# A change to a kernel

A Trainium2 kernel in raw Bass. Each change is traced through the code before it is run; then its result is given, and at the end why.

## The inputs

From the reference program:

~~~python
D_MODEL = 1024
BATCH = 1
SEQ = 256
DEPTH = 2
N_A = DEPTH // 2
N_B = DEPTH - N_A
GLA_HEADS = 4
GLA_QK = D_MODEL // 2
GLA_V = D_MODEL
GLA_HEAD_K = GLA_QK // GLA_HEADS
GLA_HEAD_V = GLA_V // GLA_HEADS
GATE_RANK = 16
GATE_TAU = 16.0
GLA_CHUNK = 64
GLA_IN = 2 * GLA_QK + 2 * GLA_V + GATE_RANK
SB_HEADS = 16
SB_HEAD_DIM = D_MODEL // SB_HEADS
BLOCK_Q = 128
D_FF = 4 * D_MODEL
DEEPNORM_ALPHA = (2.0 * DEPTH) ** 0.25
DEEPNORM_BETA = (8.0 * DEPTH) ** -0.25
LN_EPS = 1e-5
RMS_EPS = 1e-6
HEAD_DIM = 64
N_FOX_HEADS = D_MODEL // (2 * HEAD_DIM)
N_RET_HEADS = D_MODEL // (2 * HEAD_DIM)
FOX_WIDTH = N_FOX_HEADS * HEAD_DIM
RET_WIDTH = N_RET_HEADS * HEAD_DIM
MIX_WIDTH = FOX_WIDTH + RET_WIDTH
D_FF_2 = -(-8 * D_MODEL // (3 * 128)) * 128
CONV_WIDTH = 3
PLE_DIM = 256
Q_BLOCK = 128
RET_CHUNK = 128
ROPE_BASE = 10000.0
NORM_EPS = 1e-6
GN_EPS = 1e-5
IN_SIZES = (FOX_WIDTH, FOX_WIDTH, FOX_WIDTH, N_FOX_HEADS, RET_WIDTH, RET_WIDTH, RET_WIDTH, RET_WIDTH)
def setup_inputs(seed=0):
    out = dict(first_inputs(seed))
    for name, value in second_inputs(seed + 1).items():
        if name != "x":
            out[name + "_2"] = value
    return out
def setup_inputs(seed=0):
    import zlib
    import numpy as np
    out = dict(_drawn_inputs(seed))
    spreads = {}
    factors = {'gla_b_a': 4.48,
     'gla_norm_g': 8.0,
     'forget_bias_2': 25.52,
     'conv_b_2': 8.0,
     'ple_norm_w_2': 5.037}
    for name, (base, spread) in spreads.items():
        noise = np.random.default_rng([zlib.crc32(name.encode()), seed]).standard_normal(out[name].shape)
        drawn = base * np.exp(spread * noise) if base else spread * noise
        out[name] = __import__('jax').numpy.asarray(drawn.astype(out[name].dtype))
    for name, factor in factors.items():
        out[name] = (out[name] * factor).astype(out[name].dtype)
    return out
~~~

## The kernel

This version passes the check below. Parts that the changes do not touch are left out, as marked.

~~~python
import concourse.bass as bass
from concourse import mybir
from contextlib import ExitStack
import numpy as np
S = 256
D = 1024
NT = D // 128
FF = 4096
FF2 = 2816
DEPTH = 2
CW = 2048
N_UP = FF // 256
N_FF = FF2 // 256
FT = FF2 // 128
# ... lines 15 to 17 left out
GLA_H, SB_H, FOX_H, RET_H = 4, 16, 8, 8
GLA_SCALE = 128 ** -0.5
C_GLA_IN = 0
C_GLA_O = C_GLA_IN + 12
C_MLP = [C_GLA_O + 4, 0]
C_SB_IN = C_MLP[0] + 2 * N_UP
C_SB_O = C_SB_IN + 12
C_MLP[1] = C_SB_O + 4
# ... lines 26 to 29 left out
C_FFN = [c + 18 for c in C_IN]
# ... lines 31 to 33 left out
RAW, SPLIT = 6, 3
AHEAD = 2
FREE = dict(gla_in=0, mlp0=12, sb_in=12 + N_UP, mlp1=24 + N_UP, in0=24 + 2 * N_UP, in1=38 + 2 * N_UP)
ZERO = dict(ffn0=0, ffn1=1)
H_OF = {1: 0, 7: 4, 11: 6}
PV = dict(ln_g=0, ln_b=32, b_a=64, gla_g=68, attn_w=70, ffn_w=86, ple_w=102, fin_w=118, conv_w=126,
          conv_b=126 + 6 * FT)
NPV = 126 + 8 * FT
# ... lines 42 to 48 stand in the diff
        def sb(name, shape, dt=f32):
            return ctx.enter_context(nc.sbuf_tensor(name, shape, dt))
        def sem(name):
            return ctx.enter_context(nc.semaphore(name))
        raw = sb("raw", [128, RAW, CW])
        whi = sb("whi", [128, SPLIT, CW], f32r)
        wlo = sb("wlo", [128, SPLIT, CW], f32r)
        hT = sb("hT", [128, NT, S])
        xs = sb("xs", [128, NT, 2, S], f32r)
        xhi, xlo = xs[:, :, 0, :], xs[:, :, 1, :]
        y = sb("y", [128, NT, S])
        sq = sb("sq", [128, NT, S])
        qT = sb("qT", [128, NT, S])
        kT = sb("kT", [128, NT, S])
        v = sb("v", [128, 2, D])
        gT = sb("gT", [128, NT, S])
# ... lines 65 to 82 left out
        ident, blk, tri, neg, perm = (const(n, 128) for n in ("ident", "blk", "tri", "neg", "perm"))
# ... lines 84 to 88 left out
        yf, sqf, qf, kf, gf, hf = (flat(t) for t in (y, sq, qT, kT, gT, hT))
# ... lines 90 to 94 left out
        def pair(t, j):
            return t[:, 2 * j:2 * j + 2, :]
        def two(ap):
            return ap.rearrange("p (t s) -> p t s", t=2)
        acc = ctx.enter_context(nc.psum_tensor("acc", [128, NT, S], f32))
        ring = ctx.enter_context(nc.psum_tensor("ring", [128, 4, 512], f32))
        def bank(i):
            return ring[:, i, :]
        def acc_bank(i):
            return acc[:, 2 * i:2 * i + 2, :].rearrange("p t s -> p (t s)")
        def in_bank(j):
            return j if j < 4 else j % 2
        raw_in = [sem(f"raw_in{i}") for i in range(RAW)]
        hi_made, lo_made = sem("hi_made"), sem("lo_made")
        chunk_used = sem("chunk_used")
        gemm_free = sem("gemm_free")
        const_in, x_in, par_in, dec_in, p_in = (sem(n) for n in ("const_in", "x_in", "par_in", "dec_in", "p_in"))
        out_made, out_in = sem("out_made"), sem("out_in")
        acc_zero, acc_done, out_done = sem("acc_zero"), sem("acc_done"), sem("out_done")
        xh_made, x_made, h_made = sem("xh_made"), sem("x_made"), sem("h_made")
        y_made, mean_done, yc_made = sem("y_made"), sem("mean_done"), sem("yc_made")
        sq_made, var_done, rs_made = (sem(n) for n in ("sq_made", "var_done", "rs_made"))
        hid_cross, hid_sq, hid_hi, hid_lo = (sem(n) for n in ("hid_cross", "hid_sq", "hid_hi", "hid_lo"))
        a_cross, a_sum, g_cross, g_sum = (sem(n) for n in ("a_cross", "a_sum", "g_cross", "g_sum"))
        a_copied, conv_step, conv_made, gelu_made = (sem(n) for n in ("a_copied", "conv_step", "conv_made", "gelu_made"))
        prod_made, prod_hi, prod_lo = sem("prod_made"), sem("prod_hi"), sem("prod_lo")
        p_hi, p_lo, sig_made = sem("p_hi"), sem("p_lo"), sem("sig_made")
        wf_made, r_col_done, r_col_copied = sem("wf_made"), sem("r_col_done"), sem("r_col_copied")
        silu_made, sq_summed = sem("silu_made"), sem("sq_summed")
        z_scaled, gelu_scaled = sem("z_scaled"), sem("gelu_scaled")
        xt_in, gb_in = sem("xt_in"), sem("gb_in")
        ln_acc, ln_mean, ln_rs, ln_h, ln_T = (sem("ln_" + n) for n in ("acc", "mean", "rs", "h", "T"))
        dve_own, act_own, pool_own = sem("dve_own"), sem("act_own"), sem("pool_own")
        (a1_done, a1_copied, gate_done, g_ln, g_cum, g_exp, g_kend, g_dec, g_attd, g_attc, g_attm, g_ktd, g_ktc,
# ... lines 129 to 135 stand in the diff
            sem("ret_" + n) for n in ("rot", "rdy", "s", "m", "o", "c", "mean", "yc", "sq", "var", "rs"))
        def tok(t, half):
            return slice(t * D + half * 512, t * D + half * 512 + 512)
        def ln_bank(n, t, half):
            return acc_bank(2 * t + half) if n % 2 else bank(2 * t + half)
        def turn_bank(n, t, half):
            return bank(2 * t + half) if n % 2 else acc_bank(2 * t + half)
        def four(ap):
# ... lines 144 to 149 stand in the diff
            def mark(self, ins):
                self.n += 1
                ins.then_inc(self.s, 1)
                return self.n
            def need(self, n):
                self.eng.wait_ge(self.s, n)
            def sync(self, ins):
                self.need(self.mark(ins))
        block = ctx.enter_context(nc.Block())
        @block.sync
        def _(sp):
            sp.dma_start(hT[:, :, :], xT).then_inc(x_in, 16)
            for c in range(RAW):
                sp.dma_start(raw[:, c, :], wstream[c]).then_inc(raw_in[c], 16)
            with sp.Fori(1, N_CHUNKS // RAW) as m:
                for j in range(RAW):
                    sp.wait_ge(lo_made, m * RAW + (j + 1 - RAW))
                    sp.dma_start(raw[:, j, :], wstream[m * RAW + j]).then_inc(raw_in[j], 16)
            for c in range(N_CHUNKS // RAW * RAW, N_CHUNKS):
                sp.wait_ge(lo_made, c + 1 - RAW)
                sp.dma_start(raw[:, c % RAW, :], wstream[c]).then_inc(raw_in[c % RAW], 16)
            for j in range(4):
                sp.wait_ge(out_made, j + 1)
                sp.dma_start(out[:, 2 * j:2 * j + 2, :], pair(y, j)).then_inc(out_in, 16)
            sp.wait_ge(out_in, 4 * 16)
# ... lines 175 to 178 left out
        def split_hi(act, c, m=0, per=RAW):
# ... lines 180 to 184 left out
            act.copy(whi[:, c % SPLIT, :], raw[:, c % RAW, :]).then_inc(hi_made, 1)
        def split_lo(dve, c, m=0, per=RAW):
            if c >= N_CHUNKS:
                return
            dve.wait_ge(hi_made, m * per + (c + 1))
            if c >= SPLIT:
                dve.wait_ge(chunk_used, m * per + (c - SPLIT + 1))
            dve.tensor_tensor(wlo[:, c % SPLIT, :], raw[:, c % RAW, :], whi[:, c % SPLIT, :].bitcast(f32),
                              ALU.subtract).then_inc(lo_made, 1)
        @block.tensor
        def _(pe):
# ... lines 196 to 199 left out
            def gemm(c, b, x_need=None, tokens_out=False, m=0, x_turned=False):
# ... lines 201 to 203 left out
                if x_need is not None:
                    for k in range(NT):
                        if x_turned and k % 4 == 0:
                            pe.wait_ge(x_made, 4 * x_need + 3 + k // 4)
                        if not x_turned and k % 2 == 0:
                            pe.wait_ge(x_made, 4 * x_need + k // 2 + 1)
# ... lines 210 to 224 left out
            def wide_gemm(c, b, x_need=None, mc=0, x_turned=False):
                pe.wait_ge(lo_made, mc + (c + 1))
                wh, wl = whi[:, c % SPLIT, :], wlo[:, c % SPLIT, :]
                order = ([(k, t) for k in range(NT) for t in range(2)] if x_need is not None else
                         [(k, t) for t in range(2) for k in range(NT)])
                for k, t in order:
                    if x_need is not None and t == 0:
                        if x_turned and k % 4 == 0:
                            pe.wait_ge(x_made, 4 * x_need + 3 + k // 4)
                        if not x_turned and k % 2 == 0:
                            pe.wait_ge(x_made, 4 * x_need + k // 2 + 1)
                    w = slice(k * 256 + t * 128, k * 256 + t * 128 + 128)
                    pe.matmul(bank(b + t)[:, 0:256], wl[:, w], xhi[:, k, :], start=k == 0, stop=False,
                              skip_group_check=True)
# ... lines 239 to 257 left out
            def last_two(n, a, b, src):
# ... lines 259 to 262 left out
                for half in range(2):
                    rows_half(n, cb, 0, half, *xb, False, True).then_inc(ln_acc, 1)
                for half in range(2):
                    mm = rows_half(n, ca, 1, half, *xa, False, False)
                mm.then_inc(chunk_used, 1)
                rows_half(n, cb, 1, 0, *xb, False, True).then_inc(ln_acc, 1)
                turn(n, 0, src)
# ... lines 270 to 284 stand in the diff
                pe.wait_ge(lo_made, c0 + 3)
                pe.wait_ge(x_made, 4 * X + 3)
                end = last_two(n, (c0 + 2, *x_of(2)), (c0 + 3, *x_of(3)), hf)
                next(end)
                pe.wait_ge(lo_made, c0 + 4)
                pe.wait_ge(x_made, 4 * X + 4)
                for _ in end:
                    pass
            def down(c, s, mc=0, last=False):
                pe.wait_ge(lo_made, mc + (c + 1))
                for k in range(2):
                    for t in range(NT):
                        w = slice(k * D + t * 128, k * D + t * 128 + 128)
                        mm = three(acc[:, t, :], whi[:, c % SPLIT, w], wlo[:, c % SPLIT, w], hhi[:, s, k, :],
                                   hlo[:, s, k, :], False, False, skip_group_check=True)
# ... lines 300 to 311 left out
            def ple_projection(c, L):
                pe.wait_ge(lo_made, c + 1)
                pe.wait_ge(p_lo, L + 1)
                for j in range(4):
                    pe.wait_ge(y_made, 4 * (2 + 3 * L) + j + 1)
                    for k in range(2):
                        for t in (2 * j, 2 * j + 1):
                            w = slice(k * D + t * 128, k * D + t * 128 + 128)
                            mm = three(acc[:, t, :], whi[:, c % SPLIT, w], wlo[:, c % SPLIT, w], hhi[:, 2, k, :],
                                       hlo[:, 2, k, :], k == 0 and t % 2 == 0, k == 1, skip_group_check=True)
                mm.then_inc(chunk_used, 1)
            def product_by_rows(c0, X, before_high, after_first):
                for j in range(4):
                    c = c0 + j
                    pe.wait_ge(lo_made, c + 1)
                    pe.wait_ge(x_made, 4 * X + j + 1)
                    for half in range(2):
                        if j == 0 and half and before_high is not None:
                            pe.wait_ge(*before_high)
                        for k in range(2):
                            for t in range(4 * half, 4 * half + 4):
                                w = slice(k * D + t * 128, k * D + t * 128 + 128)
                                mm = three(bank(t // 2)[:, (t % 2) * 256:(t % 2) * 256 + 256], whi[:, c % SPLIT, w],
                                           wlo[:, c % SPLIT, w], xhi[:, 2 * j + k, :], xlo[:, 2 * j + k, :],
                                           j == 0 and k == 0 and t % 2 == 0, j == 3 and k == 1, skip_group_check=True)
                                if j == 3 and k == 1 and t % 2 and t < NT - 1:
                                    mm.then_inc(out_done, 1)
# ... lines 339 to 352 stand in the diff
                    return hhi[:, i % 3, :, :], hlo[:, i % 3, :, :]
                def step(i, m=0):
                    cu = c0 + 2 * i - 1
                    if i > 1:
                        pe.wait_ge(gemm_free, m * 6 + (free + i - 1))
                    wide_gemm(cu, 2 * (i % 2), mc=m * 12)
                    if i == N_UP - 1:
# ... lines 360 to 362 left out
                    for t in range(2):
                        for half in range(2):
                            mm = rows_half(m1, cu + 1, t, half, *hid(i - 1), i == 1, False)
                    mm.then_inc(chunk_used, 1)
                wide_gemm(c0, 0, x_need, x_turned=True)
# ... lines 368 to 374 left out
                pe.wait_ge(lo_made, c0 + 2 * N_UP - 1)
# ... lines 376 to 378 left out
                pe.wait_ge(lo_made, c0 + 2 * N_UP)
                for _ in end:
                    pass
            def ffn(L, x_need):
                c0, b = C_FFN[L], N_FF * L
# ... lines 384 to 401 left out
            def score_pair(b0, b1, t, l, r):
                even, odd = slice(0, 64), slice(64, 128)
                pe.matmul(b0[:, 0:256], l[even, t, 0:128], r[even, t, :], start=True, stop=False, skip_group_check=True)
                pe.matmul(b1[:, 0:256], l[odd, t, 0:128], r[odd, t, :], start=True, stop=False, skip_group_check=True)
                m0 = pe.matmul(b0[:, 256:384], l[even, t, 128:256], r[even, t, 128:256], start=False, stop=False,
                               skip_group_check=True)
                m1 = pe.matmul(b1[:, 256:384], l[odd, t, 128:256], r[odd, t, 128:256], start=False, stop=False,
                               skip_group_check=True)
                return m0, m1
            def value_pair(t, col, W0, W1):
                o0, o1 = acc[0:64, t, :], acc[64:128, t, :]
                pe.matmul(o0, v[:, 0, col:col + 64], W0[:, 0:256], start=True, stop=False, skip_group_check=True)
                pe.matmul(o1, v[:, 0, col + 64:col + 128], W1[:, 0:256], start=True, stop=False, skip_group_check=True)
                pe.matmul(o0[:, 128:256], v[:, 1, col:col + 64], W0[:, 256:384], start=False, stop=True,
                          skip_group_check=True)
                return pe.matmul(o1[:, 128:256], v[:, 1, col + 64:col + 128], W1[:, 256:384], start=False, stop=True,
                                 skip_group_check=True)
# ... lines 419 to 460 left out
            def variance(h):
                pe.wait_ge(g_sq, h + 1)
                if h >= 2:
                    pe.wait_ge(g_rs, h - 1)
                for e in range(2):
                    mm = pe.matmul(bank(2 + h % 2)[:, 0:256], ones, kT[:, 2 * h + e, :],
                                   start=(e == 0), stop=(e == 1))
                mm.then_inc(g_var, 1)
            for h in range(GLA_H):
                for e in range(2):
                    ec = h * 256 + e * 128
                    for t in range(2):
                        pe.matmul(acc[:, 2 * h + e, t * 128:t * 128 + 128], v[:, t, ec:ec + 128],
                                  attm[:, t, h * 128:h * 128 + 128], start=True, stop=False, skip_group_check=True)
                        for n in (2 * t, 2 * t + 1):
                            if n:
                                sc = (n - 1) * 1024 + ec
                                mm = pe.matmul(acc[:, 2 * h + e, n * 64:n * 64 + 64], misc[:, sc:sc + 128],
                                               qT[:, h, n * 64:n * 64 + 64], start=False, stop=True,
                                               skip_group_check=True)
                mm.then_inc(g_od, 1)
# ... lines 482 to 511 stand in the diff
                def forget_logits():
                    if L == 0:
                        pe.wait_ge(wf_made, 1)
                    for k in range(NT):
                        mm = pe.matmul(acc[0:FOX_H, 0, :], wf_sb[:, L, k, :], hT[:, k, :], start=(k == 0),
                                       stop=(k == NT - 1))
                    mm.then_inc(f_log, 1)
                def scale_column():
                    pe.wait_ge(rs_made, 3 * L + 1)
                    for t in range(2):
                        mm = pe.matmul(acc[:, 4, t:t + 1], rs1[:, t * 128:t * 128 + 128], ident[:, 0:1],
                                       start=(t == 0), stop=True, skip_group_check=True)
                    mm.then_inc(r_col_done, 1)
                def rotate(n):
                    pe.wait_ge(gemm_free, FREE[f"in{L}"] + 8 + 2 * n)
# ... lines 527 to 534 left out
                def fox_scores(p):
                    done = FOX_H * L
                    if p == 0:
                        pe.wait_ge(f_cum, L + 1)
                        pe.wait_ge(gemm_free, FREE[f"in{L}"] + 4)
                    else:
                        pe.wait_ge(f_tc, done + 2 * p)
                    for part in range(4):
                        for h in (2 * p, 2 * p + 1):
                            b, q, k, nc_h = bank(2 + h % 2), qT[head(h), p, :], kT[head(h), p, :], y[0:FOX_H, h, :]
                            if part == 0:
                                pe.matmul(b[:, 0:128], q[:, 0:128], k[:, 0:128], start=True, stop=False,
                                          skip_group_check=True)
                            elif part == 1:
                                pe.matmul(b[:, 128:384], q[:, 128:256], k, start=False, stop=False,
                                          skip_group_check=True)
                            elif part == 2:
                                pe.matmul(b[:, 0:128], ones[0:FOX_H, :], nc_h[:, 0:128], start=False, stop=False,
                                          skip_group_check=True)
                            else:
                                pe.matmul(b[:, 128:384], ones[0:FOX_H, :], nc_h, start=False, stop=True,
                                          skip_group_check=True).then_inc(f_z, 1)
# ... lines 557 to 563 left out
                def fox_values(p):
                    if p == 0:
                        pe.wait_ge(gemm_free, FREE[f"in{L}"] + 6)
                    pe.wait_ge(f_tc, FOX_H * L + 2 * p + 2)
                    value_pair(p, p * 128, sqf[:, 768:1152], sqf[:, 1152:1536]).then_inc(f_o, 2)
                for j in range(14):
                    if j >= 4:
                        pe.wait_ge(gemm_free, FREE[f"in{L}"] + (j - 3 if j < 6 else j - 1))
# ... lines 572 to 584 left out
                for i in range(RET_H // 2 + 1):
                    if i < RET_H // 2:
# ... lines 587 to 589 left out
                        if i == 1:
                            pe.wait_ge(gemm_free, FREE[f"in{L}"] + 14)
                        if i >= 2:
                            pe.wait_ge(r_m, RET_H * L + 2 * i - 2)
                        m0, m1 = score_pair(bank((2 + 2 * i) % 4), bank((3 + 2 * i) % 4), 4 + i, kT, qT)
                        m0.then_inc(r_s, 1)
                        m1.then_inc(r_s, 1)
                    if i >= 1:
                        h = 2 * i - 2
                        pe.wait_ge(r_m, RET_H * L + h + 2)
                        W0, W1 = (sqf[:, (g % 4) * 384:(g % 4) * 384 + 384] for g in (h, h + 1))
                        value_pair(4 + i - 1, 512 + h * 64, W0, W1).then_inc(r_o, 2)
# ... lines 602 to 621 left out
        def _(act):
            own = Own(act, act_own)
# ... lines 624 to 627 left out
            def x_high(X, src, waits):
                for j in range(4):
                    act.wait_ge(*waits(j))
                    act.copy(pair(xhi, j), src(j)).then_inc(xh_made, 1)
# ... lines 632 to 643 left out
            def layer_norm(n, X):
                def scale(t):
# ... lines 646 to 678 left out
            def evacuate(c, n, dest, between):
                for j in range(n):
                    split_hi(act, c + j + AHEAD)
                    act.wait_ge(chunk_used, c + j + 1)
                    d, func, scale = dest(j)
                    if func is None:
                        act.copy(d, two(bank(j % 4))).then_inc(gemm_free, 1)
                    else:
                        act.activation(d, two(bank(j % 4)), func, scale=scale).then_inc(gemm_free, 1)
                    if j in between:
                        between[j]()
            def v_part(j):
                return v[:, :, j * 256:j * 256 + 256]
            def ahead(c, n):
                for j in range(n):
                    split_hi(act, c + j + AHEAD)
            def mlp(n):
                c0, free, h0 = C_MLP[n], FREE[f"mlp{n}"], N_UP * n
                def crossed(c, i, m=0):
                    act.wait_ge(chunk_used, m * 12 + (c + 1))
                    act.copy(pair(qT, i % 3), cross_half(2 * (i % 2))).then_inc(hid_cross, 1)
                def high(i, m=0):
                    s = i % 3
                    act.wait_ge(hid_sq, m * 6 + (h0 + i + 1))
                    act.copy(hhi[:, s, :, :], pair(qT, s)).then_inc(hid_hi, 1)
# ... lines 704 to 718 left out
            def ffn(L):
                c0, b = C_FFN[L], N_FF * L
# ... lines 721 to 725 left out
                def a_crossed(c, i, m=0):
                    act.wait_ge(chunk_used, m * RAW + (c + 1))
                    act.copy(two(yf[:, 0:512]), cross_half(0)).then_inc(a_cross, 1)
                def g_crossed(c, i, m=0):
                    act.wait_ge(chunk_used, m * RAW + (c + 1))
                    act.copy(two(yf[:, 512:1024]), cross_half(2)).then_inc(g_cross, 1)
                def high(i, m=0):
                    s = i % 2
                    act.wait_ge(prod_made, m * 2 + (b + i + 1))
                    act.copy(hhi[:, s, :, :], two(gf[:, s * 512:s * 512 + 512])).then_inc(prod_hi, 1)
# ... lines 736 to 759 left out
            def a1_copy():
                act.wait_ge(a1_done, 1)
                act.copy(a1_sb, acc[0:16, 0, :]).then_inc(a1_copied, 1)
                act.wait_ge(x_made, 4)
                act.dma_start(hf, xtok).then_inc(xt_in, 16)
            def gate_ln():
                act.wait_ge(gate_done, 1)
                act.wait_ge(par_in, 5 * 16)
                for h in range(GLA_H):
                    n = own.mark(act.activation(sqf[:, h * 256:h * 256 + 256], acc[:, 2 + h, :], ACT.Abs,
                                                bias=par("b_a", h)))
                own.need(n)
                own.sync(act.activation(sqf[:, 0:1024], sqf[:, 0:1024], ACT.Exp, scale=-1.0))
                act.activation(sqf[:, 0:1024], sqf[:, 0:1024], ACT.Ln, bias=1.0).then_inc(g_ln, 1)
            def gate_exp():
                act.wait_ge(g_cum, 2)
                act.activation(yf[:, 0:1024], yf[:, 0:1024], ACT.Exp, scale=1 / 16).then_inc(g_exp, 1)
                act.activation(sqf[:, 0:1024], yf[:, 1024:2048], ACT.Exp, scale=1 / 16).then_inc(g_exp, 1)
                act.activation(sqf[:, 1024:2048], yf[:, 1024:2048], ACT.Exp, scale=-1 / 16).then_inc(g_exp, 1)
# ... lines 779 to 788 left out
            act.copy(yf[:, 512:1024], ring[:, 1, :]).then_inc(g_ktc, 1)
            for t in range(2):
                act.wait_ge(g_attd, t + 1)
                act.copy(sqf[:, 1024 + t * 512:1536 + t * 512], ring[:, 2 + t, :]).then_inc(g_attc, 1)
            split_hi(act, C_GLA_O + AHEAD)
            def squares_of_o(h):
                act.wait_ge(g_od, h + 1)
                act.activation(pair(kT, h), pair(acc, h), ACT.Square).then_inc(g_sq, 1)
            def inverse_root_of_o(h):
                act.wait_ge(g_var, h + 1)
                power(rs[:, h * 256:h * 256 + 256], bank(2 + h % 2)[:, 0:256], 1 / 256, RMS_EPS).then_inc(g_rs, 1)
            def high_of_o(h):
                act.wait_ge(h_made, H_OF[1] + h + 1)
                act.copy(pair(xhi, h), pair(y, h)).then_inc(xh_made, 1)
            for i in range(GLA_H + 3):
                if i < GLA_H:
                    squares_of_o(i)
                if 0 <= i - 1 < GLA_H:
# ... lines 807 to 810 left out
            for j in range(1, 3):
                split_hi(act, C_GLA_O + j + AHEAD)
            layer_norm(0, 2)
            split_hi(act, C_GLA_O + 3 + AHEAD)
            act.dma_start(misc[:, 0:2048], decay).then_inc(dec_in, 16)
            act.wait_ge(ln_h, 4)
            load_gb(1)
            mlp(0)
            layer_norm(1, 3)
            split_hi(act, C_MLP[0] + 2 * N_UP - 1 + AHEAD)
            def sb_dest(j):
                if j < 4:
                    return pair(kT, j), None, None
# ... lines 824 to 848 stand in the diff
            split_hi(act, C_SB_O + 3 + AHEAD)
            act.wait_ge(ln_h, 12)
            load_gb(3)
            mlp(1)
            layer_norm(3, None)
            split_hi(act, C_MLP[1] + 2 * N_UP - 1 + AHEAD)
            for L in range(DEPTH):
                X = 6 + 4 * L
                if L:
                    act.wait_ge(p_lo, L)
                act.dma_start(two(gf[:, 1024:1536]), pT[L]).then_inc(p_in, 16)
# ... lines 860 to 864 left out
                inverse_root(3 * L, acc[:, 7, :], RMS_EPS)
                def forget_ln():
# ... lines 867 to 869 left out
                    act.activation(cum[:, 0, :], cum[:, 0, :], ACT.Ln, bias=1.0).then_inc(f_ln, 1)
                def p_high():
                    act.wait_ge(p_in, 16 * (L + 1))
                    act.copy(hhi[:, 2, :, :], two(gf[:, 1024:1536])).then_inc(p_hi, 1)
# ... lines 874 to 877 left out
                act.copy(r_col[:, :], acc[:, 4, 0:2]).then_inc(r_col_copied, 1)
                for j in (3, 4):
                    split_hi(act, C_IN[L] + j + AHEAD)
                def v_evacuate(j, part):
                    act.wait_ge(chunk_used, C_IN[L] + j + 1)
                    act.wait_ge(gemm_free, FREE[f"in{L}"] + j)
# ... lines 884 to 886 left out
                    act.activation(dest[:, 1, :], b[:, 256:512], ACT.Copy, scale=r_col[:, 1:2]).then_inc(gemm_free, 1)
                for j in range(4, 14):
# ... lines 889 to 899 left out
                    elif i < FOX_H:
                        for h in (i - 1, i):
# ... lines 902 to 904 left out
                            act.copy(sqf[:, 768 + (h % 2) * 384:1152 + (h % 2) * 384],
                                     bank(2 + h % 2)[:, 0:384]).then_inc(f_tc, 1)
                    if j == 9:
                        p_high()
                    if j >= 12:
                        act.wait_ge(gemm_free, FREE[f"in{L}"] + j + 1)
# ... lines 911 to 913 left out
                for j in range(2):
                    act.wait_ge(f_o, FOX_H * L + 4 * j + 4)
                    act.copy(pair(xhi, j), pair(acc, j)).then_inc(xh_made, 1)
                for j in range(2):
                    act.wait_ge(r_o, RET_H * L + 4 * j + 4)
                    act.copy(pair(y, 2 + j), pair(acc, 2 + j)).then_inc(r_c, 1)
# ... lines 920 to 922 left out
                for j in range(2):
                    act.wait_ge(r_var, 2 * L + j + 1)
                    power(rs[:, j * 512:j * 512 + 512], acc_bank(2 + j), 1 / 64, GN_EPS).then_inc(r_rs, 1)
                split_hi(act, C_OUT[L] + 1 + AHEAD)
                for j in range(2):
                    act.wait_ge(h_made, H_OF[X + 1] + j + 1)
                    act.copy(pair(xhi, 2 + j), pair(y, 2 + j)).then_inc(xh_made, 1)
# ... lines 930 to 961 left out
        def _(dve):
            own = Own(dve, dve_own)
            def x_low(X, src, js=range(4)):
                for j in js:
                    dve.wait_ge(xh_made, 4 * X + j + 1)
                    dve.tensor_tensor(pair(xlo, j), src(j), pair(xhi, j).bitcast(f32), ALU.subtract).then_inc(x_made, 1)
            def ahead(c, n):
                for j in range(n):
                    split_lo(dve, c + j + AHEAD)
            def zero_acc(s, n):
                dve.wait_ge(s, n)
                dve.memset(acc[:, :, :], 0.0).then_inc(acc_zero, 1)
            def layer_norm(n, X):
                dest = yf if X is None else hf
                def residual(t, half):
                    if t and half:
                        dve.wait_ge(chunk_used, (C_GLA_O + 4, C_MLP[0] + 2 * N_UP, C_SB_O + 4, C_MLP[1] + 2 * N_UP)[n])
# ... lines 979 to 1037 left out
            def mlp(n):
                c0, free, h0 = C_MLP[n], FREE[f"mlp{n}"], N_UP * n
# ... lines 1040 to 1073 left out
            def ffn(L):
                c0, b = C_FFN[L], N_FF * L
                pads = qf[:, 0:1032].rearrange("p (a s) -> p a s", a=4)[:, :, 0:2]
                own.sync(dve.memset(pads, 0.0))
                def a_part(c, i, m=0):
# ... lines 1079 to 1081 left out
                    dve.tensor_tensor(two(at), main_half(0), two(half), ALU.add).then_inc(a_sum, 1)
# ... lines 1083 to 1085 left out
                def conv(i, m=0):
                    s = i % 2
                    dve.wait_ge(a_copied, m * 2 + (b + i + 1))
                    for step in range(3):
                        for t in range(2):
# ... lines 1091 to 1094 left out
                            if step == 0:
                                bias = pv[:, bass.ds(tile + (PV["conv_b"] + L * FT), 1)]
# ... lines 1097 to 1102 left out
                def gated(c, i, m=0):
# ... lines 1104 to 1108 left out
                    dve.tensor_tensor(two(yf[:, 1536:2048]), main_half(2), two(yf[:, 512:1024]), ALU.add).then_inc(g_sum, 1)
                    dve.wait_ge(gelu_scaled, m * 2 + (b + i + 1))
                    dve.wait_ge(g_sum, m * 2 + (b + i + 1))
                    dve.tensor_tensor(gf[:, s * 512:s * 512 + 512], kf[:, 1024 + s * 512:1536 + s * 512],
                                      yf[:, 1536:2048], ALU.mult).then_inc(prod_made, 1)
# ... lines 1114 to 1164 left out
            dve.wait_ge(gemm_free, 4)
            dve.wait_ge(g_exp, 1)
            for h in range(GLA_H):
                dve.tensor_tensor(kT[:, 4 + h, :], kT[:, h, :], y[:, h, :], ALU.mult).then_inc(g_kend, 1)
            split_lo(dve, 6 + AHEAD)
            dve.wait_ge(g_exp, 3)
            dve.wait_ge(g_kend, GLA_H)
            own.mark(dve.scalar_tensor_tensor(qf[:, 0:1024], qf[:, 0:1024], GLA_SCALE, sqf[:, 0:1024], ALU.mult, ALU.mult))
            dve.tensor_tensor(kf[:, 0:1024], kf[:, 0:1024], sqf[:, 1024:2048], ALU.mult).then_inc(g_dec, 1)
# ... lines 1174 to 1188 left out
            split_lo(dve, C_GLA_O + AHEAD)
            for h in range(GLA_H):
                dve.wait_ge(g_rs, h + 1)
                own.sync(dve.tensor_tensor(pair(y, h), pair(acc, h), wide(rs[:, h * 256:h * 256 + 256], 2), ALU.mult))
# ... lines 1193 to 1197 left out
                if h:
                    x_low(1, lambda i: pair(y, i), [h - 1])
            x_low(1, lambda i: pair(y, i), [GLA_H - 1])
            for j in range(1, 3):
                split_lo(dve, C_GLA_O + j + AHEAD)
            dve.wait_ge(x_made, 8)
            layer_norm(0, 2)
            split_lo(dve, C_GLA_O + 3 + AHEAD)
# ... lines 1206 to 1220 stand in the diff
            split_lo(dve, C_SB_O + 3 + AHEAD)
            mlp(1)
            layer_norm(3, None)
            weighted_low(6, "attn_w", 0)
            split_lo(dve, C_MLP[1] + 2 * N_UP - 1 + AHEAD)
            def add_to_h(j, psum):
                dve.tensor_tensor(pair(hT, j), pair(hT, j), psum, ALU.add).then_inc(y_made, 1)
            for L in range(DEPTH):
                X = 6 + 4 * L
                if L:
                    weighted_low(X, "attn_w", 8 * L, (2, 3))
                    split_lo(dve, C_IN[L] - 1 + AHEAD)
                sum_squares(3 * L)
                split_lo(dve, C_IN[L] + AHEAD)
                dve.wait_ge(rs_made, 3 * L + 1)
                dve.wait_ge(f_log, L + 1)
                dve.tensor_tensor(cum[:, 1, :], acc[0:FOX_H, 0, :], rs1[0:FOX_H, :], ALU.mult).then_inc(f_logit, 1)
                def scaled(j, dest, scale=1.0):
                    dve.wait_ge(chunk_used, C_IN[L] + j + 1)
                    if j in (6, 12):
                        dve.wait_ge(gemm_free, FREE[f"in{L}"] + j)
                    dve.scalar_tensor_tensor(dest, two(bank(in_bank(j))), scale, wide(rs1, 2), ALU.mult,
                                             ALU.mult).then_inc(gemm_free, 1)
# ... lines 1244 to 1258 left out
                def rotary(n):
# ... lines 1260 to 1263 left out
                    dve.tensor_tensor(t, t, turned, ALU.add).then_inc(r_rdy, 1)
# ... lines 1265 to 1311 left out
                for j in range(2):
                    dve.wait_ge(r_mean, 2 * L + j + 1)
                    dve.scalar_tensor_tensor(pair(y, 2 + j), pair(acc, 2 + j), -1 / 64, pair(y, 2 + j), ALU.mult,
                                             ALU.add).then_inc(r_yc, 1)
                dve.wait_ge(r_yc, 2 * L + 2)
                for j in range(2):
# ... lines 1318 to 1321 left out
                    dve.tensor_tensor(t, t, gf[:, j * 512:j * 512 + 512], ALU.mult).then_inc(h_made, 1)
# ... lines 1323 to 1339 left out
                for j in range(4):
# ... lines 1341 to 1345 left out
                    dve.tensor_tensor(pair(kT, j), two(bank(j)), wide(rs1, 2), ALU.mult).then_inc(z_scaled, 1)
                    if j == 3 and L + 1 < DEPTH:
                        weighted_low(X + 4, "attn_w", 8 * L + 8, (0, 1))
                    dve.wait_ge(sig_made, 4 * L + j + 1)
                    own.sync(dve.tensor_tensor(pair(kT, j), pair(kT, j), pair(acc, j), ALU.mult))
                    add_to_h(j, pair(kT, j))
            final_norm()
        @block.gpsimd
        def _(pool):
            own = Own(pool, pool_own)
            for t in range(2):
                pool.wait_ge(g_attc, t + 1)
                a = sqf[:, 1024 + t * 512:1536 + t * 512]
                own.sync(pool.affine_select(out=a, in_=a, compare_op=ALU.is_ge, fill=0.0, base=0,
                                            pattern=[[0, 4], [1, 128]], channel_multiplier=-1))
                b = a.rearrange("p (h c) -> p h c", h=4)[:, :, 64:128]
                pool.affine_select(out=b, in_=b, compare_op=ALU.is_ge, fill=0.0, base=-64,
                                   pattern=[[0, 4], [0, 64]], channel_multiplier=1).then_inc(g_attm, 1)
            def strict(buf):
# ... lines 1365 to 1378 stand in the diff
    n = w.shape[1] // 256
    return w.reshape(NT, 128, n, 256).transpose(2, 1, 0, 3).reshape(n, 128, CW)
def _rows(w):
    n = w.shape[0] // 256
    return w.reshape(n, 2, 128, D).transpose(0, 2, 1, 3).reshape(n, 128, CW)
def _stream(i):
    w = i["gla_w_in"][0]
# ... lines 1386 to 1417 left out
def _constants():
# ... lines 1419 to 1426 left out
    parts = dict(ident=p == f, ones=np.ones((128, 256)), blk=p // 64 == f // 64, tri=-(p >= f).astype(float),
                 neg=-np.ones((128, 128)), perm=perm, scan=scan,
# ... lines 1429 to 1462 left out
~~~

## The check

Each version is built for the chip and then run in the instruction-level simulator with its race detector on. The run must end, and the outputs must be finite and agree with the reference within bounds. A version can fail by a data race, a semaphore race, a deadlock, NaN or inf, wrong values, a read of memory that it has not written, or a refusal by the build. The simulator fills memory that was never written with NaN and refuses most reads of bytes that still belong to an earlier tile.

## Change 1, to the kernel above

~~~diff
--- before.py
+++ after.py
@@ -42,7 +42,7 @@
 CONST = dict(ident=0, ones=128, blk=384, tri=512, neg=640, perm=768, scan=896, mask=1152, cos=1536, sin=1792, eps=2048)
 NCONST = 2050
 def build_program(nc, xT, xtok, lnp, wstream, wa1, wa2, wf, fbias, pT, params, consts, decay, out):
-    f32, f32r = mybir.dt.float32, mybir.dt.float32r
+    f32, f32r, i32 = mybir.dt.float32, mybir.dt.float32r, mybir.dt.int32
     ALU, ACT = mybir.AluOpType, mybir.ActivationFunctionType
     ctx = ExitStack()
     with ctx:
@@ -129,7 +129,7 @@
          g_ud, g_st, g_od, g_sq, g_var, g_rs) = (sem("gla_" + n) for n in (
              "a1_done", "a1_copied", "gate_done", "ln", "cum", "exp", "kend", "dec", "attd", "attc", "attm",
              "ktd", "ktc", "ud", "st", "od", "sq", "var", "rs"))
-        s_z, s_ln, s_sp, s_L, s_lw, s_w, s_wm, s_o = (sem("sb_" + n) for n in ("z", "ln", "sp", "L", "lw", "w", "wm", "o"))
+        s_z, s_abs, s_ln, s_sp, s_L, s_lw, s_w, s_wm, s_o = (sem("sb_" + n) for n in ("z", "abs", "ln", "sp", "L", "lw", "w", "wm", "o"))
         f_log, f_logit, f_ln, f_cum, f_z, f_mx, f_e, f_p, f_td, f_tc, f_o = (
             sem("fox_" + n) for n in ("log", "logit", "lnf", "cum", "z", "mx", "e", "p", "td", "tc", "o"))
         r_rot, r_rdy, r_s, r_m, r_o, r_c, r_mean, r_yc, r_sq, r_var, r_rs = (
@@ -144,6 +144,8 @@
             return ap.rearrange("p (f s) -> p f s", f=4)
         def x_part(x, t, half):
             return x[:, 4 * half:4 * half + 4, t * 128:t * 128 + 128]
+        def sb_bank(h):
+            return acc_bank(2 + h % 2) if h // 2 % 3 == 0 else bank((h - 2) % 6)
         class Own:
             def __init__(self, eng, s):
                 self.eng, self.s, self.n = eng, s, 0
@@ -270,15 +272,15 @@
                 rows_half(n, cb, 1, 1, *xb, False, True).then_inc(chunk_used, 1)
                 yield
                 turn(n, 1, src)
-            def rows_product(n, c0, X, before_second):
+            def rows_product(n, c0, X, before_second, order):
                 def x_of(j):
                     return xhi[:, 2 * j:2 * j + 2, :], xlo[:, 2 * j:2 * j + 2, :]
                 for j in range(2):
                     pe.wait_ge(lo_made, c0 + j + 1)
                     pe.wait_ge(x_made, 4 * X + j + 1)
-                    for t in range(2):
-                        if j == 0 and t == 1 and before_second is not None:
-                            pe.wait_ge(*before_second)
+                    for t in order:
+                        if j == 0 and t == order[1]:
+                            before_second()
                         for half in range(2):
                             mm = rows_half(n, c0 + j, t, half, *x_of(j), j == 0, False)
                     mm.then_inc(chunk_used, 1)
@@ -339,14 +341,15 @@
                     mm.then_inc(chunk_used, 1)
                     if j == 0 and after_first is not None:
                         after_first()
-            def wide_product(c, n, free, x_need, tokens, between, x_turned=False):
+            def wide_product(c, n, free, x_need, tokens, between, x_turned=False, wait_last=True):
                 for j in range(n):
                     if j >= 4:
                         pe.wait_ge(gemm_free, free + j - 3)
                     gemm(c + j, j % 4, x_need if j == 0 else None, j in tokens, x_turned=x_turned)
                     if j in between:
                         between[j]()
-                pe.wait_ge(gemm_free, free + n)
+                if wait_last:
+                    pe.wait_ge(gemm_free, free + n)
             def mlp(n, x_need, last_src):
                 c0, free, h0, m1 = C_MLP[n], FREE[f"mlp{n}"], N_UP * n, 2 * n + 1
                 def hid(i):
@@ -482,30 +485,49 @@
                 if h:
                     variance(h - 1)
             variance(GLA_H - 1)
-            rows_product(0, C_GLA_O, 1, (g_rs, GLA_H))
+            rows_product(0, C_GLA_O, 1, lambda: pe.wait_ge(g_rs, GLA_H), (0, 1))
             mlp(0, 2, hf)
-            wide_product(C_SB_IN, 12, FREE["sb_in"], 3, range(4, 8), {}, True)
-            for i in range(SB_H // 2 + 2):
-                if i < SB_H // 2:
-                    if i >= 2:
-                        pe.wait_ge(s_w, 2 * i - 2)
-                    m0, m1 = score_pair(bank(2 * i % 4), bank((2 * i + 1) % 4), i, kT, qT)
-                    m0.then_inc(s_z, 1)
-                    m1.then_inc(s_z, 1)
-                if 0 <= i - 1 < SB_H // 2:
-                    for h in (2 * i - 2, 2 * i - 1):
-                        b, L = bank(h % 4), yf[:, (h % 4) * 384:(h % 4) * 384 + 384]
-                        pe.wait_ge(s_L, h + 1)
-                        pe.matmul(b[:, 0:256], tri, L[:, 0:256], start=False, stop=False, skip_group_check=True)
-                        pe.matmul(b[:, 128:256], neg, L[:, 256:384], start=False, stop=False, skip_group_check=True)
-                        pe.matmul(b[:, 256:384], tri, L[:, 256:384], start=False, stop=True,
-                                  skip_group_check=True).then_inc(s_lw, 1)
-                if 0 <= i - 2:
-                    h = 2 * i - 4
-                    pe.wait_ge(s_wm, h + 2)
-                    W0, W1 = (sqf[:, (g % 4) * 384:(g % 4) * 384 + 384] for g in (h, h + 1))
-                    value_pair(h // 2, h * 64, W0, W1).then_inc(s_o, 2)
-            rows_product(2, C_SB_O, 4, None)
+            def sb_scores(p):
+                if p >= 3:
+                    pe.wait_ge(s_w, 2 * p - 4)
+                else:
+                    pe.wait_ge(gemm_free, FREE["sb_in"] + (9, 10, 12)[p])
+                m0, m1 = score_pair(sb_bank(2 * p), sb_bank(2 * p + 1), p, kT, qT)
+                m0.then_inc(s_z, 1)
+                m1.then_inc(s_z, 1)
+            def sb_sums(h):
+                b, L = sb_bank(h), yf[:, (h % 4) * 384:(h % 4) * 384 + 384]
+                pe.wait_ge(s_L, h + 1)
+                pe.matmul(b[:, 0:384], tri, L, start=False, stop=False, skip_group_check=True)
+                pe.matmul(b[:, 128:256], neg, L[:, 256:384], start=False, stop=True,
+                          skip_group_check=True).then_inc(s_lw, 1)
+            def sb_values(p):
+                if p >= 4:
+                    pe.wait_ge(x_made, 4 * 4 + p // 2 - 1)
+                pe.wait_ge(s_wm, 2 * p + 2)
+                W0, W1 = (sqf[:, (h % 4) * 384:(h % 4) * 384 + 384] for h in (2 * p, 2 * p + 1))
+                value_pair(p % 4, p * 128, W0, W1).then_inc(s_o, 2)
+            def sb_second():
+                sb_scores(1)
+                sb_sums(0)
+                sb_sums(1)
+            wide_product(C_SB_IN, 12, FREE["sb_in"], 3, range(4, 8), {9: lambda: sb_scores(0), 10: sb_second}, True, wait_last=False)
+            sb_sums(2)
+            sb_scores(2)
+            sb_sums(3)
+            sb_scores(3)
+            sb_values(0)
+            for p in range(2, SB_H // 2):
+                sb_sums(2 * p)
+                if p + 2 < SB_H // 2:
+                    sb_scores(p + 2)
+                sb_values(p - 1)
+                sb_sums(2 * p + 1)
+            def last_values():
+                sb_values(SB_H // 2 - 1)
+                pe.wait_ge(s_w, SB_H)
+            pe.wait_ge(s_w, SB_H - 4)
+            rows_product(2, C_SB_O, 4, last_values, (1, 0))
             mlp(1, 5, yf)
             for L in range(DEPTH):
                 X = 6 + 4 * L
@@ -824,25 +846,37 @@
                 if j < 8:
                     return v_part(j - 4), None, None
                 return pair(qT, j - 8), ACT.Copy, 0.125
-            evacuate(C_SB_IN, 12, sb_dest, {})
-            for i in range(SB_H + 2):
-                if i < SB_H:
-                    h = i
-                    a, b = gf[:, (h % 4) * 384:(h % 4) * 384 + 384], bank(h % 4)[:, 0:384]
-                    act.wait_ge(s_z, h + 1)
-                    if h >= 4:
-                        act.wait_ge(s_sp, h - 3)
-                    own.sync(act.activation(a, b, ACT.Abs))
-                    own.sync(act.activation(a, a, ACT.Exp, scale=-1.0))
-                    act.activation(a, a, ACT.Ln, bias=1.0).then_inc(s_ln, 1)
-                if i >= 2:
-                    h = i - 2
-                    act.wait_ge(s_lw, h + 1)
-                    if h >= 4:
-                        act.wait_ge(s_o, h - 3)
-                    act.activation(sqf[:, (h % 4) * 384:(h % 4) * 384 + 384], bank(h % 4)[:, 0:384],
-                                   ACT.Exp).then_inc(s_w, 1)
-            x_high(4, lambda j: pair(acc, j), lambda j: (s_o, 4 * j + 4))
+            def sb_logs(h):
+                a = gf[:, (h % 5) * 384:(h % 5) * 384 + 384]
+                act.wait_ge(s_abs, h + 1)
+                own.sync(act.activation(a, a, ACT.Exp, scale=-1.0))
+                act.activation(a, a, ACT.Ln, bias=1.0).then_inc(s_ln, 1)
+            def sb_weights(h):
+                act.wait_ge(s_lw, h + 1)
+                if h >= 4:
+                    act.wait_ge(s_o, h - 3)
+                act.activation(sqf[:, (h % 4) * 384:(h % 4) * 384 + 384], sb_bank(h)[:, 0:384],
+                               ACT.Exp).then_inc(s_w, 1)
+            def sb_out_high(j):
+                act.wait_ge(s_o, 4 * j + 4)
+                act.copy(pair(xhi, j), pair(acc, j % 2)).then_inc(xh_made, 1)
+            def sb_first():
+                sb_logs(0)
+                sb_logs(1)
+            def sb_second():
+                sb_logs(2)
+                sb_logs(3)
+                sb_weights(0)
+                sb_weights(1)
+            evacuate(C_SB_IN, 12, sb_dest, {9: sb_first, 10: sb_second})
+            for h in range(4, SB_H):
+                sb_weights(h - 2)
+                sb_logs(h)
+                if h in (9, 13, 15):
+                    sb_out_high((9, 13, 15).index(h))
+            sb_weights(SB_H - 2)
+            sb_weights(SB_H - 1)
+            sb_out_high(3)
             load_gb(2)
             ahead(C_SB_O, 3)
             layer_norm(2, 5)
@@ -1206,15 +1240,50 @@
             mlp(0)
             layer_norm(1, 3)
             split_lo(dve, C_MLP[0] + 2 * N_UP - 1 + AHEAD)
-            ahead(C_SB_IN, 12)
-            for h in range(SB_H):
-                s = (h % 4) * 384
+            def sb_abs(h):
+                s = (h % 5) * 384
+                dve.wait_ge(s_z, h + 1)
+                if h >= 5:
+                    dve.wait_ge(s_sp, h - 4)
+                z = sb_bank(h)[:, 0:384]
+                dve.tensor_scalar(gf[:, s:s + 384].bitcast(i32), z.bitcast(i32), 0x7FFFFFFF, None,
+                                  ALU.bitwise_and).then_inc(s_abs, 1)
+            def sb_softplus(h):
+                s, a = (h % 4) * 384, gf[:, (h % 5) * 384:(h % 5) * 384 + 384]
                 dve.wait_ge(s_ln, h + 1)
                 if h >= 4:
                     dve.wait_ge(s_lw, h - 3)
-                dve.scalar_tensor_tensor(yf[:, s:s + 384], bank(h % 4)[:, 0:384], 0.0, gf[:, s:s + 384], ALU.max,
-                                         ALU.add).then_inc(s_sp, 1)
-            x_low(4, lambda j: pair(acc, j))
+                dve.scalar_tensor_tensor(yf[:, s:s + 384], sb_bank(h)[:, 0:384], 0.0, a, ALU.max, ALU.add).then_inc(s_sp, 1)
+            def sb_out_low(j):
+                x_low(4, lambda i: pair(acc, i % 2), [j])
+            ahead(C_SB_IN, 10)
+            for h in (0, 1):
+                sb_abs(h)
+            for h in (0, 1):
+                sb_softplus(h)
+            split_lo(dve, C_SB_IN + 10 + AHEAD)
+            for h in (2, 3):
+                sb_abs(h)
+            for h in (2, 3):
+                sb_softplus(h)
+            split_lo(dve, C_SB_IN + 11 + AHEAD)
+            sb_abs(4)
+            sb_abs(5)
+            sb_softplus(4)
+            sb_abs(6)
+            sb_abs(7)
+            sb_softplus(5)
+            sb_abs(8)
+            sb_abs(9)
+            for p in range(3, SB_H // 2):
+                sb_softplus(2 * p)
+                sb_softplus(2 * p + 1)
+                if p + 2 < SB_H // 2:
+                    sb_abs(2 * p + 4)
+                    sb_abs(2 * p + 5)
+                if p in (4, 6, 7):
+                    sb_out_low((4, 6, 7).index(p))
+            sb_out_low(3)
             for j in range(3):
                 split_lo(dve, C_SB_O + j + AHEAD)
             layer_norm(2, 5)
@@ -1365,14 +1434,14 @@
                 d = buf.rearrange("p (b s) -> p b s", b=3)[:, 0:3:2, :]
                 return pool.affine_select(out=d, in_=d, compare_op=ALU.is_gt, fill=0.0, base=0,
                                           pattern=[[0, 2], [1, 128]], channel_multiplier=-1)
-            for i in range(SB_H + 2):
-                if i < SB_H:
-                    pool.wait_ge(s_sp, i + 1)
-                    strict(yf[:, (i % 4) * 384:(i % 4) * 384 + 384]).then_inc(s_L, 1)
-                if i >= 2:
-                    h = i - 2
-                    pool.wait_ge(s_w, h + 1)
-                    strict(sqf[:, (h % 4) * 384:(h % 4) * 384 + 384]).then_inc(s_wm, 1)
+            for h in range(SB_H + 2):
+                if h >= 2:
+                    g = h - 2
+                    pool.wait_ge(s_w, g + 1)
+                    strict(sqf[:, (g % 4) * 384:(g % 4) * 384 + 384]).then_inc(s_wm, 1)
+                if h < SB_H:
+                    pool.wait_ge(s_sp, h + 1)
+                    strict(yf[:, (h % 4) * 384:(h % 4) * 384 + 384]).then_inc(s_L, 1)
 def _tiles(a, n=None):
     return np.ascontiguousarray(a.reshape(-1, 128, a.shape[-1]).transpose(1, 0, 2))
 def _cols(w):
~~~

### Trace

1. The hunks in order.
 - `i32` is added to the dtypes. Semaphore `s_abs` is added.
 - `sb_bank(h)`: pairs 0, 3, 6 use `acc_bank(2)` and `acc_bank(3)`; pairs 1, 4, 7 use ring banks 0, 1; pairs 2, 5 use ring banks 2, 3.
 - `rows_product` takes a callable and a row order; `wide_product` gets `wait_last`.
 - PE: scores move into the input product, the sums become two matmuls, values go to tile `p % 4`, and the last values move into `rows_product`.
 - ACT: Abs goes away; Exp/Ln run on five `gf` slots; output copies read `pair(acc, j % 2)`.
 - DVE: `sb_abs` by bit mask, softplus, and `x_low` piecemeal.
 - Pool: the weight mask now precedes the L mask.

2. Operands of `sb_abs`. It reads 384 four-byte PSUM words and writes SBUF, with one PSUM input, which is legal. In raw-bit mode the Trainium skill (scalar operands and raw-bit mode) says AND is exact on the 32-bit lane and an immediate is a raw 32-bit pattern. `0x7FFFFFFF` then clears the sign. How the builder encodes the Python integer is not printed; this stays a small risk. Five slots end at 1920 of `gf`'s 2048 columns.

3. Bank reuse. Does `sb_scores(p)` overwrite a bank still read? It waits `s_w >= 2p-4`, the weights of pair p-3: p=3 waits 2 (h=0,1, acc banks 2,3), p=4 waits 4 (h=2,3, ring 0,1), p=7 waits 10 (h=8,9, ring 0,1). Before those weights come `s_lw`, `s_L`, `s_sp`, so the DVE reads of the same bank are finished too. ACT no longer reads scores before the sums, so DVE and ACT never read one bank together.

4. The first three pairs against the product. `sb_scores(0)` follows gemm 9 and waits `FREE+9`: kT (j 0–3) and qT tiles 0,1 (j=8) are in place. Its acc banks held layer norm 1's accumulators (`ln_bank` for odd n); the first gemm of this product waits `x_made` up to 16, behind that norm's output. `sb_scores(1)` waits `FREE+10`, so ring banks 0 and 1 (j=8, 9) are evacuated. gemm 11 goes to ring 3 after `FREE+8`. `sb_scores(2)` waits `FREE+12`, which replaces the dropped final wait and covers rings 2, 3, all of qT and v. Every later PE read comes behind it.

5. Deadlock at the start? Chunk numbers are relative to `C_SB_IN`.
 - DVE `ahead(C_SB_IN, 10)` splits chunks through 11; chunk 11 needs ACT's split in evacuation j=9 and gemm 8.
 - ACT then enters `sb_first`; logs 0,1 need `s_abs` 2, from scores(0), which needs only gemm_free 9.
 - DVE softplus 0,1 follow, then `split_lo` of chunk 12, whose high part ACT makes at j=10 after logs 1. gemm 10 already has its low part.
 - ACT `sb_second`: logs 2,3 need scores(1), which need gemm_free 10, reached before `sb_first`. Weights 0,1 need sums 0,1, which need Pool's `s_L` 2 from softplus 0,1.
 - Chunk 13 is split by ACT at j=11 and DVE follows. No cycle.

6. First trips after the product. PE: sums(2) needs `s_L` 3; Pool at h=2 first needs `s_w` 1, given in `sb_second`. Scores(2), sums(3), scores(3) on `s_w` 2, values(0) on `s_wm` 2 (Pool h=3). DVE: abs 4, 5, softplus 4 needs `s_ln` 5; ACT at h=4 runs weights(2) on `s_lw` 3, already reached. Abs 8 needs scores(4), which need `s_w` 4, from weights(3) at ACT h=5 on `s_lw` 4 (sums(3)). Nothing there needs softplus 6. These close in order.

7. Middle trip p=4 to 5. PE sums(8) needs softplus(8), which needs logs(8) at ACT h=8 after weights(6): `s_lw` 7, `s_o` 3, and values(1) made 4. Scores(6) needs `s_w` 8, weights(7) at h=9. ACT h=9 ends with `sb_out_high(0)`, `s_o >= 4`, met. DVE p=4 ends with out_low(0), making `x_made` 17. PE p=5 reaches values(4), which waits 17; DVE's abs 12,13 before it need scores(6), issued in p=4. Satisfied.

8. Last trips. ACT h=13 out_high(1) needs `s_o` 8; DVE p=6 gives `x_made` 18; values(6) in p=7 waits 18. ACT h=15 out_high(2) needs `s_o` 12, from values(5) in p=6. Weights(15) needs `s_lw` 16 and `s_o` 12. PE waits `s_w` 12 before the rows; values(7), `s_wm` 16 and `s_w` 16 come before the second row half. out_high(3) needs `s_o` 16, from values(7). All reachable.

9. Value tiles. p=4,5 rewrite tiles 0,1 in acc bank 0 only after `x_made` 17, when both ACT and DVE have read pair 0. p=6,7 rewrite acc bank 1 after 18. Do later readers meet PE in one bank? out 2 reads bank 0 with `s_o` 12 while values 6,7 write bank 1. A `start=True` in a shared bank clears only bits; the neighbour tile's sum is already complete, so its data stays.

10. SBUF slots. `gf` slot h%5: abs(h) waits `s_sp >= h-4`, softplus(h-5) finished, hence logs as well. `yf` slot h%4: softplus waits `s_lw >= h-3`, the sums of h-4 finished. `sqf`: weights wait `s_o >= h-3`; the step of 2 makes h=4 and h=5 both need values(0). Reordering Pool changes no count. `xhi` pair 0 is written after `s_o` 4, which PE issues after all gemms of this product.

11. Sums arithmetic. Scores set bits on columns 0:256 with start and 256:384 without; the clear bits there make the second overwrite. `tri` over 0:384 plus `neg` of columns 256:384 into 128:256 equals the three former matmuls. 384 fp32 columns fit a bank.

12. Output rows. For n=2 `ln_bank` is ring: order (1,0) writes rings 2,3 first, free at `s_w` 12 (pair 5, h=10,11), then 0,1 after `s_w` 16 (pair 7). j=0 needs `x_made` 17 and j=1 needs 18, both already reached; chunks 12 and 13 are split before `sb_abs(4)`. The n=0 call keeps its wait and order. `last_two` is partly left out; the printed `x_made` 20 wait sits between its parts, while `turn` uses acc banks whose readers end at 20 provided its unseen yield precedes the t=0 closing rows that use `xb`.

13. Weighing. No unmet wait, uncovered reuse or altered sum was found. The riskiest access is values(4) overwriting acc tile 0, closed by `pe.wait_ge(x_made, 4 * 4 + p // 2 - 1)`. What remains is the integer immediate's encoding. The version is expected to pass.

Verdict before the run: it passes the check (chance of passing: 88 in 100).

### Result

The version passed the check. It also gave the right result on a Trainium2 chip.

## Why change 1 passed

A near version failed with a data race:

~~~text
RaceCondition: Single-core race (core 0)
WRITE(gT) without proper synchronization with prior op READ(gT) which is DVE instruction #210, but this WRITE is only synchronized with DVE instructions through #207.
Prior Instruction I-8519 : DVE TensorScalarPtr wait:S[sb_lw]>=2 out=[dt.float32@y_set+384:[[2048, 128], [1, 384]]] in=[dt.float32@ring_set+1536:[[2048, 128], [1, 384]], 0, dt.float32@gT_set+384:[[2048, 128], [1, 384]]] op0=AluOpType.max reverse0=False op1=AluOpType.add reverse1=False apply_transpose=False is_tensor_scalar_addr=False is_scalar_tensor_tensor=True is_tensor_tensor_scan=False negate_second_output=False  update:S[sb_sp]++1
[cut]
~~~

From that version to this one:

~~~diff
--- before.py
+++ after.py
@@ -848,5 +848,5 @@
                 return pair(qT, j - 8), ACT.Copy, 0.125
             def sb_logs(h):
-                a = gf[:, (h % 4) * 384:(h % 4) * 384 + 384]
+                a = gf[:, (h % 5) * 384:(h % 5) * 384 + 384]
                 act.wait_ge(s_abs, h + 1)
                 own.sync(act.activation(a, a, ACT.Exp, scale=-1.0))
@@ -1242,16 +1242,17 @@
             split_lo(dve, C_MLP[0] + 2 * N_UP - 1 + AHEAD)
             def sb_abs(h):
-                s = (h % 4) * 384
+                s = (h % 5) * 384
                 dve.wait_ge(s_z, h + 1)
+                if h >= 5:
+                    dve.wait_ge(s_sp, h - 4)
                 z = sb_bank(h)[:, 0:384]
                 dve.tensor_scalar(gf[:, s:s + 384].bitcast(i32), z.bitcast(i32), 0x7FFFFFFF, None,
                                   ALU.bitwise_and).then_inc(s_abs, 1)
             def sb_softplus(h):
-                s = (h % 4) * 384
+                s, a = (h % 4) * 384, gf[:, (h % 5) * 384:(h % 5) * 384 + 384]
                 dve.wait_ge(s_ln, h + 1)
                 if h >= 4:
                     dve.wait_ge(s_lw, h - 3)
-                dve.scalar_tensor_tensor(yf[:, s:s + 384], sb_bank(h)[:, 0:384], 0.0, gf[:, s:s + 384], ALU.max,
-                                         ALU.add).then_inc(s_sp, 1)
+                dve.scalar_tensor_tensor(yf[:, s:s + 384], sb_bank(h)[:, 0:384], 0.0, a, ALU.max, ALU.add).then_inc(s_sp, 1)
             def sb_out_low(j):
                 x_low(4, lambda i: pair(acc, i % 2), [j])
~~~

The easiest break is the scratch in `gf`: `sb_abs` runs ahead of `sb_softplus` on the same engine, and the Trainium skill says that same-engine order alone does not make every dependence safe. Five slots and `dve.wait_ge(s_sp, h - 4)` hold it: `sb_abs(h)` overwrites the slot that `sb_softplus(h-5)` read, and `s_sp` at h-4 means that this softplus has finished.

The near version used `h % 4` with no such wait. Its message names the read: `wait:S[sb_lw]>=2`, `y_set+384`, `ring_set+1536` and `gT_set+384` fit h=5 (slot 1, ring bank 3), so #210 is softplus 5. Counting back over abs 7 and abs 6, #207 is softplus 4. The unnamed write is likely `sb_abs(9)`, since 9 % 4 = 1. Its wait is `s_z` 10, from `sb_scores(4)`, which PE issues after `sb_sums(4)`; that needs `s_L` 5, hence softplus 4 only. This matches "only synchronized with DVE instructions through #207". `sb_abs(8)` reuses slot 0, read by #207, and was covered.

Now abs 9 takes slot 4, read by softplus 4, and waits for `s_sp` 5. The rule, synchronization between a DVE read and a later DVE write of the same slot, comes from the message; here a semaphore wait gives it. Whether the near version goes wrong on a chip was not run.

The trace in hindsight. The forecast was right. Step 10 decided it: with `gf` slot h%5, "abs(h) waits `s_sp >= h-4`, softplus(h-5) finished" covers the earlier read of the slot; for h=9 it recounts to `s_sp` 5 and softplus 4. Step 13 chose `sb_values(4)` as the riskiest access; its closing wait is 16 + 4 // 2 - 1 = 17, correct, but the near run points at the scratch slots. Step 2's open doubt, how the builder encodes `0x7FFFFFFF`, is settled by the simulator and chip results. Step 12 rested on left-out lines of `last_two` and its unseen yield; the pass agrees with that assumption but does not print those lines.

To carry over. When one engine is made to write scratch slots several heads ahead of its own reads, count for each write which earlier read of that slot the waits cover; an indirect chain through another engine may reach only an earlier head.
